# A change to a kernel

A Trainium2 kernel in raw Bass. Each change is traced through the code before it is run; then its result is given, and at the end why.

## The inputs

From the reference program:

~~~python
D_MODEL = 1024
BATCH = 1
SEQ = 512
DEPTH = 1
CHUNK = 64
HEAD_DIM = 64
D_A = 384
HEADS_A = D_A // HEAD_DIM
D_B = 256
HEADS_B = D_B // HEAD_DIM
D_C = 384
HEADS_C = D_C // HEAD_DIM
D_MIX = D_A + D_B + D_C
IN_COLS = 2 * D_A + 3 * D_B + 2 * D_C
CONV_A_WIDTH = 31
CONV_B_WIDTH = 3
SG_BLOCK = 128
PEER_HEADS = 8
D_KEY = 256
N_KEYS = 128
N_EXPERTS = N_KEYS * N_KEYS
TOPK = 16
PEER_BLOCK = 128
PLE_DIM = 256
EPS = 1e-6
D_MIX_2 = D_MODEL
SB_HEADS = 8
SB_HEAD_DIM = 64
SB_WIDTH = SB_HEADS * SB_HEAD_DIM
POOL_WINDOWS = (2, 4, 8, 16)
POOL_GROUPS = len(POOL_WINDOWS)
POOL_WIDTH = D_MIX_2 - SB_WIDTH
POOL_GROUP_DIM = POOL_WIDTH // POOL_GROUPS
IN_PROJ_COLS = 3 * SB_WIDTH + POOL_WIDTH
Q_BLOCK = 128
N_MEM = 256
MEM_HEADS = 4
MEM_HEAD_DIM = D_MODEL // MEM_HEADS
N_EXPERTS_2 = 32
TOP_K = 4
D_FF = D_MODEL
SWIGLU_LIMIT = 7.0
SWIGLU_ALPHA = 1.702
MOE_BLOCK = 128
RMS_EPS = 1e-5
_drawn_inputs = setup_inputs
def setup_inputs(seed=0):
    out = dict(first_inputs(seed))
    for name, value in second_inputs(seed + 1).items():
        if name != "x":
            out[name + "_2"] = value
    return out
def setup_inputs(seed=0):
    import zlib
    import numpy as np
    out = dict(_drawn_inputs(seed))
    spreads = {}
    factors = {'ln_c_b': 2.682,
     'g_mem_q_2': 2.695,
     'b_expert_in_2': 8.0,
     'b_expert_out_2': 8.0,
     'ln_a_b': 2.706,
     'g_ple': 2.695,
     'g_ffn': 3.083}
    for name, (base, spread) in spreads.items():
        noise = np.random.default_rng([zlib.crc32(name.encode()), seed]).standard_normal(out[name].shape)
        drawn = base * np.exp(spread * noise) if base else spread * noise
        out[name] = jnp.asarray(drawn.astype(out[name].dtype))
    for name, factor in factors.items():
        out[name] = (out[name] * factor).astype(out[name].dtype)
    return out
~~~

## The kernel

This version passes the check below. Parts that the changes do not touch are left out, as marked.

~~~python
from contextlib import ExitStack
from itertools import chain
import numpy as np
import concourse.bass as bass
from concourse import mybir
ALU = mybir.AluOpType
ACT = mybir.ActivationFunctionType
F32 = mybir.dt.float32
BF16 = mybir.dt.bfloat16
F16 = mybir.dt.float16
I32 = mybir.dt.int32
U32 = mybir.dt.uint32
AX = mybir.AxisListType.X
P = 128
S = 512
D = 1024
NT = S // P
# ... lines 18 to 25 left out
PH = 8
NK = 128
TOPK = 16
# ... lines 29 to 36 left out
NE = 32
EK = 4
FF = 1024
EPS1, EPS2 = 1e-6, 1e-5
CHUNK = 4096
NOVER = 29
NBO = 32
# ... lines 44 to 46 left out
def capacity(p):
    return 64 + 32 * (p < 16) + 32 * (p < 3) + 32 * (p == NE - 1)
LONG = (3, 4, 5, 0, 6, 7, 8, 1, 9, 10, 11, 2, 12, 13, 14)
ORDER = [NE - 1] + [p for i, p in enumerate(LONG) for p in (p, 16 + i)]
# ... lines 51 to 97 left out
def build(nc, t, out):
    ctx = ExitStack()
    with ctx:
# ... lines 101 to 106 left out
        tok = arena[:, 4 * CHUNK:5 * CHUNK].rearrange("p (t d) -> p t d", t=NT)
# ... lines 108 to 115 left out
        bank = ctx.enter_context(nc.psum_tensor("banks", [P, 8, NC], F32))
        def const(name, lo=0, hi=None):
            o, w = _C[name]
            return cst[:, o + lo:o + (w if hi is None else hi)]
# ... lines 120 to 126 left out
        pe_done = sem("pe_done")
        dve_done = sem("dve_done")
# ... lines 129 to 137 left out
        def steps(eng, labels):
            s = Steps(at[eng], labels)
            at[eng] = s.end()
            return s
# ... lines 142 to 149 left out
        nth = [place[0:i + 1].count(place[i]) for i in range(len(chunks))]
        def chunk_view(i):
            _, k, n = chunks[i]
# ... lines 153 to 156 left out
        def wait_chunk(eng, i):
            eng.wait_ge(chunk_in[place[i]], 16 * nth[i])
        def over(x, n, p=P):
            return x.rearrange("p (g o) -> p g o", o=1).to_broadcast([p, x.shape[1], n])
        class Projection:
# ... lines 162 to 176 left out
            def product(self, eng, i, n):
# ... lines 178 to 184 left out
                mm.then_inc(pe_done, 1)
            def turn(self, eng, i):
                eng.wait_ge(dve_done, self.dv["scale", i])
                for n in range(2):
# ... lines 189 to 191 left out
                    mm.then_inc(pe_done, 1)
            def square(self, eng, i):
# ... lines 194 to 196 left out
                nc.scalar.activation(stat[:, 8 + i:9 + i], stat[:, i:i + 1], ACT.Sqrt, scale=1.0 / D,
                                     bias=const("eps", self.eps_col, self.eps_col + 1)).then_inc(act_done, 1)
            def add(self, eng, i, n):
                eng.wait_ge(pe_done, self.pe["p", i, n])
# ... lines 201 to 209 left out
            def out(self, eng, i):
                for n in range(2):
                    eng.wait_ge(pe_done, self.pe["t", i, n])
                    nc.vector.tensor_copy(self.dstT[:, 4 * n:4 * n + 4, i * P:(i + 1) * P],
                                          bank[:, self.turns[i][n], :].rearrange("p (k m) -> p k m", k=4)).then_inc(dve_done, 1)
        def region(lo, n):
            return X[:, lo:lo + n]
# ... lines 217 to 242 left out
        dvl = []
# ... lines 244 to 248 left out
        dv = steps("dve", dvl)
        with nc.Block() as block:
            @block.sync
            def _(sp):
# ... lines 253 to 260 left out
            def _(eng):
                for i in range(NT):
                    eng.wait_ge(x_in[i], 16)
                    nc.scalar.activation(tok[:, i, :], h[:, i, :], ACT.Square, accum_out=stat[:, i:i + 1]).then_inc(act_done, 1)
# ... lines 265 to 267 left out
                    nc.scalar.activation(stat[:, 4 + i:5 + i], stat[:, i:i + 1], ACT.Sqrt, scale=1.0 / D,
                                         bias=const("eps", 0, 1)).then_inc(act_done, 1)
            @block.vector
            def _(eng):
                gain = param("g_mix")
                for i in range(NT + 1):
                    if i < NT:
# ... lines 275 to 278 left out
                        nc.vector.tensor_scalar(tok[:, i, :], h[:, i, :], rstd, None, ALU.mult).then_inc(dve_done, 1)
                    if i == 1:
                        eng.wait_ge(param_in, 16)
                    if i:
                        for hf in range(2):
                            eng.wait_ge(pe_done, pe["t", i - 1, hf])
                            nc.vector.tensor_tensor(aT[:, 4 * hf:4 * hf + 4, (i - 1) * P:i * P],
                                                    bank[:, 2 * (i - 1) + hf, :].rearrange("p (k m) -> p k m", k=4),
                                                    over(gain[:, 4 * hf:4 * hf + 4], P), ALU.mult).then_inc(dve_done, 1)
            @block.tensor
            def _(eng):
                for i in range(NT):
                    eng.wait_ge(dve_done, dv["scale", i])
                    for hf in range(2):
# ... lines 293 to 295 left out
                        mm.then_inc(pe_done, 1)
# ... lines 297 to 311 left out
        dv = steps("dve", [("pad", c) for c in range(TA)] + [("glu", c) for c in range(TA)]
                   + [x for k in range(WA) for x in V_LN.get(k, []) + [("tap", k, c) for c in range(TA)]]
                   + [("am", 0), ("am", 1), ("ar", 0), ("as", 0), ("u1", 0), ("u2", 0)] + [("u1", 1, i) for i in range(TC)] + [("u2", 1)]
                   + [("ar", 1, 0), ("ar", 1, 1), ("as", 1, 0), ("ar", 1, 2), ("as", 1, 1), ("as", 1, 2)])
# ... lines 316 to 328 left out
        def mixer_sync(sp):
# ... lines 330 to 334 left out
            for c in range(5):
                sp.wait_ge(pe_done, pe["z", max(j for j in range(NJ) if jobs[j][0] == c)])
                load_chunk(sp, C_IN + c + 4)
            projection.sync(sp)
            sp.wait_ge(pe_done, pe["mix", TC - 1])
            sp.wait_ge(dve_done, dv["tap", WA - 1, TA - 1])
            sp.dma_start(keysT[:, :, :], t["sub_keys_T"][:, :, :]).then_inc(late_in, 16)
        def mixer_scalar(eng):
            for j, (_, _, c, tt) in enumerate(jobs):
                eng.wait_ge(pe_done, pe["z", j])
# ... lines 345 to 359 left out
            eng.wait_ge(pe_done, pe["av", 0])
            nc.scalar.activation(zT[:, VAL:VAL + TA, FIRST], bank[:, 3, 0:TA * P].rearrange("p (c m) -> p c m", c=TA), ACT.Sqrt,
                                 bias=const("eps", 0, 1)).then_inc(act_done, 1)
# ... lines 363 to 370 left out
            for c in range(TA):
                eng.wait_ge(pe_done, pe["av", 1, c])
                nc.scalar.activation(zT[:, VAL + c, OTHERS], bank[:, 4 + c, 0:S - P], ACT.Sqrt,
                                     bias=const("eps", 0, 1)).then_inc(act_done, 1)
# ... lines 375 to 377 left out
        def mixer_vector(eng):
            def v_norm(k):
                if k == 19:
# ... lines 381 to 385 left out
                    nc.vector.tensor_tensor(v24, v24, over(m24, HD), ALU.subtract).then_inc(dve_done, 1)
# ... lines 387 to 389 left out
                if k == 25:
# ... lines 391 to 393 left out
                    nc.vector.tensor_tensor(v24, v24, over(r24, HD), ALU.mult).then_inc(dve_done, 1)
# ... lines 395 to 420 left out
            eng.wait_ge(pe_done, pe["am"])
# ... lines 422 to 427 left out
            eng.wait_ge(pe_done, pe["mix", TC - 1])
# ... lines 429 to 453 left out
        def mixer_tensor(eng):
            for j, (c, col, ch, tt) in enumerate(jobs):
# ... lines 456 to 467 left out
                mm.then_inc(pe_done, 1)
            def mix(i):
# ... lines 470 to 475 left out
                mm.then_inc(pe_done, 1)
# ... lines 477 to 480 left out
            mm.then_inc(pe_done, 1)
# ... lines 482 to 488 left out
            mm.then_inc(pe_done, 1)
# ... lines 490 to 492 left out
            for c in range(TA):
                nc.tensor.matmul(bank[:, 4 + c, 0:S - P], const("bones"), zT[:, GATE + c, OTHERS], start=True, stop=True).then_inc(pe_done, 1)
        def mixer_gpsimd(eng):
# ... lines 496 to 505 left out
            for k in range(WB):
                for c in range(TB):
                    w = param("conv_b_w", c * WB + k, c * WB + k + 1)
                    eng.tensor_scalar(dst[k][:, c, :], yb_in[:, c, k:k + S], w, None, ALU.mult).then_inc(pool_done, 1)
# ... lines 510 to 518 left out
        GK = PH * TOPK
        PAIR = 2
        HALF = P // 2
        BLOCK = P // 4
        HT = GK // 2
# ... lines 524 to 548 left out
        hot = region(o + 512, 2 * TOPK * TOPK)
        spare3 = sb("spare3", [P, 3 * D // 2])
        cand = spare3[:, 992:992 + TOPK * TOPK]
        which = spare3[:, 1248:1248 + TOPK]
# ... lines 553 to 586 left out
        for tt in range(NT):
# ... lines 588 to 652 left out
        for i, (pair, _, rest) in enumerate(Q_PAIRS):
# ... lines 654 to 712 left out
        LAST = PASSES - 1
# ... lines 714 to 807 left out
        mx, nmx, rs, ri = ([stat[:, 96 + 8 * i:104 + 8 * i]] + [stat[:, 66 + 4 * i:70 + 4 * i]] * LAST for i in range(4))
        POOL_AT = 1
        pel, acl, dvl, pol = [], [], [], []
# ... lines 811 to 994 left out
        for tt in range(NT):
# ... lines 996 to 1216 left out
        def early_pe(eng, s):
# ... lines 1218 to 1273 left out
            def squares(name, ks):
                for k in ks:
# ... lines 1276 to 1278 left out
                    mm = nc.tensor.matmul(bank[:, b, 0:WS[s]], const("ones"), sqs[s][k], start=k % 4 == 0, stop=k % 4 == 3)
# ... lines 1280 to 1393 left out
        def early_act(eng, s):
# ... lines 1395 to 1418 left out
            def softplus(g):
# ... lines 1420 to 1427 left out
                nc.scalar.activation(x, x, ACT.Ln, bias=const("ones", 0, 1)).then_inc(mid_act, did("act", ("ln", s, g)))
# ... lines 1429 to 1472 left out
            for n, name in enumerate(("psum", "ssum")):
                eng.wait_ge(*when("pe", (name, s)))
                nc.scalar.activation(dev[s][n], bank[:, placed_in[name, s], 0:WS[s]], ACT.Sqrt, scale=1.0 / S,
                                     bias=const("eps", 1, 2)).then_inc(mid_act, did("act", (name[0] + "sd", s)))
# ... lines 1477 to 1617 left out
        def softmax_dve(eng, s):
            for j in range(2 * len(TILES[s])):
# ... lines 1620 to 1622 left out
                nc.vector.tensor_reduce(mx[s][:, 2 * j:2 * j + 2], of_k(bank[:, placed_in[use], :], 2), AX, ALU.max)\
                  .then_inc(mid_dve, did("dve", ("mx", s, j)))
                eng.wait_ge(*when("dve", ("mx", s, j)))
                nc.vector.tensor_scalar(nmx[s][:, 2 * j:2 * j + 2], mx[s][:, 2 * j:2 * j + 2], -SCALE, None, ALU.mult)\
                  .then_inc(mid_dve, did("dve", ("ng", s, j)))
        def shares_dve(eng, s):
# ... lines 1629 to 1633 left out
            for j in range(n):
                pr = prob[s][:, j // 2, j % 2 * 2:j % 2 * 2 + 2, :]
                nc.vector.tensor_tensor(pr, pr, over(ri[s][:, 2 * j:2 * j + 2], NMEM), ALU.mult).then_inc(mid_dve, did("dve", ("p", s, j)))
# ... lines 1637 to 1681 left out
        with nc.Block() as block:
            @block.sync
            def _(sp):
                mixer_sync(sp)
                sp.wait_ge(dve_done, projection.dv["scale", NT - 1])
                sp.dma_start(xn_dram[P:S, :].rearrange("(t p) d -> p t d", p=P), rows[:, 1:NT, :]).then_inc(rows_out, 16)
# ... lines 1688 to 1696 left out
            def _(eng):
                mixer_gpsimd(eng)
                between = Aside(chain(mid_gpsimd(eng, 0), mid_gpsimd(eng, 1)))
                for tt in range(NT):
                    for k in range(GK):
# ... lines 1702 to 1708 left out
                        elif place_of[n] in (0, 1):
                            eng.wait_ge(pe_done, projection.pe["p", 3, 0])
                        elif place_of[n] in (2, 3, 5):
                            eng.wait_ge(pe_done, projection.pe["p", 3, 1])
# ... lines 1713 to 1725 left out
            def _(eng):
                def find(tt, hd):
# ... lines 1728 to 1764 left out
                    nc.vector.tensor_tensor(hot3, over(cf, TOPK), iota16, ALU.is_equal).then_inc(top, 1)
                    yield
                    eng.wait_ge(top, at_["hot"])
# ... lines 1768 to 1774 left out
                    if tt:
                        nth = (tt - 1) * PH + hd
                        if nth:
                            eng.wait_ge(index_spread, 16 * nth)
                        nc.vector.scalar_tensor_tensor(out=which, in0=ef[:, 0:TOPK], scalar=float(NK), in1=ef[:, TOPK:2 * TOPK],
# ... lines 1780 to 1784 left out
                    for q in range(4):
                        g, lo = q // 2, q % 2
                        src = slice(g * HALF, (g + 1) * HALF)
                        nc.vector.scalar_tensor_tensor(out=spread[lo * HALF:(lo + 1) * HALF, :, g], in0=ef[src, lo * 8:lo * 8 + 8],
                                                       scalar=float(NK), in1=ef[src, TOPK + lo * 8:TOPK + lo * 8 + 8],
                                                       op0=ALU.mult, op1=ALU.add).then_inc(top, 1)
                        yield
                def weigh(tt, h0, h1):
# ... lines 1793 to 1800 left out
                    if tt:
                        part = ce[:, h0:h1, :]
                        nc.vector.tensor_tensor(part, part, over(sm[:, PH + h0:PH + h1], TOPK), ALU.mult).then_inc(top, 1)
# ... lines 1804 to 1806 left out
                    for q in range(4):
                        g, lo = q // 2, q % 2
                        src = slice(g * HALF, (g + 1) * HALF)
                        nc.vector.tensor_tensor(spread[lo * HALF:(lo + 1) * HALF, :, :, g], ce[src, h0:h1, lo * 8:lo * 8 + 8],
                                                over(sm[src, PH + h0:PH + h1], 8, HALF), ALU.mult).then_inc(top, 1)
# ... lines 1812 to 1831 left out
                nc.vector.tensor_tensor(ident4, const("iota", 0, BLOCK), const("emod", 0, BLOCK), ALU.is_equal).then_inc(ident2_ok, 1)
# ... lines 1833 to 1841 left out
                for _ in range(length(START[0])):
# ... lines 1843 to 1851 left out
                for _ in opening:
# ... lines 1853 to 1856 left out
                for tt in range(NT):
                    for k in range(GK):
# ... lines 1859 to 1871 left out
                        for _ in range(steps_by(n + 1) - steps_by(n)):
# ... lines 1873 to 1881 left out
            def _(eng):
                def exponentials(item):
                    _, tt, h0, h1 = item
# ... lines 1885 to 1909 left out
                for g in range(2, AHEAD + 1):
# ... lines 1911 to 1914 left out
                    if g == 2:
                        eng.wait_ge(pe_done, projection.pe["p", 3, 1])
# ... lines 1917 to 1932 left out
                def spread_out():
                    heads, nth = 0, 0
# ... lines 1935 to 1989 left out
            def _(eng):
# ... lines 1991 to 2053 left out
                for pair in range(NT * GK // PAIR):
# ... lines 2055 to 2059 left out
                    for half in range(2):
                        for g in range(PAIR):
                            if tt:
                                lo, width = (2 * (k // HT) + g + 2 * half) % 4 * BLOCK, BLOCK
                                first, last = k % HT == 0, k % HT == HT - PAIR
                            else:
                                lo, width = g * HALF, HALF
                                first, last = k == 0, k == GK - PAIR
                            mm = nc.tensor.matmul(bank[lo:lo + width, sum_bank[tt] + half, :], diag[:, (n + g) % NDIAG, 0:width],
                                                  places[place_of[n + g]][:, D + half * NC:D + (half + 1) * NC],
                                                  start=first, stop=last, skip_group_check=True)
# ... lines 2071 to 2077 left out
        lgT = region(o, P)
        o += P
        lg = region(o, NT * NE).rearrange("p (t e) -> p t e", t=NT)
# ... lines 2081 to 2085 left out
        tf = region(o, NT * 8).rearrange("p (t k) -> p t k", t=NT)
        o += NT * 8
        oh, oh2 = (extra[:, lo:lo + NT * EK * NE].rearrange("p (t k e) -> p t k e", t=NT, k=EK) for lo in (384, 896))
        Mf = region(o, NT * NE).rearrange("p (t e) -> p t e", t=NT)
        o += NT * NE
        M = region(o, NT * NE // 2).bitcast(BF16).rearrange("p (t e) -> p t e", t=NT)
        o += NT * NE // 2
        lt16 = region(o, P // 2).bitcast(BF16)
        ones16 = region(o + P // 2, P // 2).bitcast(BF16)
# ... lines 2095 to 2105 stand in the diff
        o += NE * NE
        key, pos, cntf, cape, spare, nb2, bend2, bst2 = (region(o + i * NE, NE) for i in range(8))
        o += 8 * NE
        oge = region(o, NE * MAXO).rearrange("p (e j) -> p e j", e=NE)
        o += NE * MAXO
        NPAIR = NT * EK
        rsel, psel, caps, beyond, rowa, r2, r64, q2, b2sel, base1, base2, gap = (region(o + i * NPAIR, NPAIR) for i in range(12))
# ... lines 2113 to 2118 stand in the diff
        gk = small(0, NPAIR)
        srow = small(16, NPAIR, I32)
        posf = small(32, NE)
        expert_at = small(64, NE, I32)
        slots = small(96, NE, I32)
        blk2f = small(128, NBO + 1)
        blk2 = small(161, NBO + 1, I32)
        slots2 = small(194, NBO + 1, I32, 64)
        hot = sb("hot", [3 * NE, NE], BF16)
# ... lines 2128 to 2142 left out
        parts = [[(0, 64)] + ([(64, capacity(p) - 64)] if capacity(p) > 64 else []) for p in ORDER]
        pieces = [sum(nrows // 32 for x in parts[0:i] for _, nrows in x[1:]) for i in range(NE + 1)]
        seconds = [sum(len(x) - 1 for x in parts[0:i]) for i in range(NE + 1)]
# ... lines 2146 to 2170 left out
        def placed(s, c):
            return SLOTS[(6 * s + c) % 9]
        def loads(s, c):
            return 16 * ((6 * s + c) // 9 + 1)
# ... lines 2175 to 2190 stand in the diff
            with eng.Fori(0, NBO // BATCH) as batch:
                with eng.If(batch * BATCH < n):
                    with eng.Fori(0, BATCH) as i:
                        b = batch * BATCH + i
# ... lines 2195 to 2201 left out
        with nc.Block() as block:
            @block.sync
            def _(sp):
                for s, p in enumerate(ORDER):
                    if s == 0:
                        e6 = 0
                    else:
# ... lines 2209 to 2215 stand in the diff
                        if i == 5:
                            sp.wait_ge(pool_done, po["midc"])
                        if i == 7:
                            sp.wait_ge(rows_in, 16)
                        if i == 8:
                            sp.wait_ge(pe_done, pe["slots2"])
# ... lines 2222 to 2233 left out
                for i in range(3):
                    sp.wait_ge(w_loaded[i], 16 * 22)
                for c in range(6):
                    sp.wait_ge(w_loaded[placed(NE, c)], n * 16 + loads(NE, c) - 16)
# ... lines 2238 to 2245 stand in the diff
                    eng.indirect_dma_start(xg[0:cap, :], None, moe_dram, bass.IndirectOffsetOnAxis(ap=slots[0:cap, p:p + 1], axis=0))\
                       .then_inc(rows_in, 16)
                eng.wait_ge(dve_done, dv["slots2"])
                def body(b):
                    eng.wait_ge(x_t, b * 2 + 2 * NE)
                    eng.sem_inc(pool_turn, 1)
                    eng.tensor_copy(curs[:, :], slots2[:, bass.ds(b, 1)]).then_inc(curs_ready, 1)
# ... lines 2253 to 2258 left out
            def _(eng):
# ... lines 2260 to 2264 left out
                mm.then_inc(pe_done, 1)
                eng.wait_ge(dve_done, dv["lgT"])
                nc.tensor.transpose(bank[:, 1, 0:P], lgT, ident).then_inc(pe_done, 1)
                eng.wait_ge(dve_done, dv["M"])
                for j in range(NT):
                    mm = nc.tensor.matmul(bank[:, 2, 0:NE], ones16, M[:, j, :], start=j == 0, stop=j == NT - 1)
                mm.then_inc(pe_done, 1)
                for tt in range(NT):
                    for j in range(tt + 1):
# ... lines 2274 to 2283 stand in the diff
                        yield slice(n * nrows, (n + 1) * nrows), n * width, width
                def transpose_rows(cap, i):
                    for k in range(4):
                        mm = nc.tensor.transpose(bank[:, XB + i, k * P:k * P + cap], xg[0:cap, (4 * i + k) * P:(4 * i + k + 1) * P],
# ... lines 2288 to 2316 left out
                for i in range(2):
                    transpose_rows(capacity(ORDER[0]), i)
                for s, p in enumerate(ORDER):
                    w = [slot(placed(s, c)) for c in range(6)]
                    one_hot = hot[:, p:p + 1].to_broadcast([3 * NE, 64])
                    nth = [s + 1, seconds[s] + 1]
                    last = len(parts[s]) - 1
                    eng.wait_ge(x_e, 2 * s + 2)
# ... lines 2325 to 2330 stand in the diff
                            mm = into(b_[i], r0, nrows, c, w[c])
                            if i == last:
# ... lines 2333 to 2339 stand in the diff
                                                      start=c2 == 0, stop=c2 == NPAIR - 1)
                            mm.then_inc(pe_done, 1)
                    if s + 1 < NE:
                        eng.wait_ge(rows_in, 16 * (s + 2))
                        transpose_rows(capacity(ORDER[s + 1]), 0)
                    if s == 0:
                        eng.wait_ge(dve_done, dv["slots2"])
                    eng.wait_ge(act_ok[0], 2 * s + 1)
                    transpose_act(0, 0)
                    if s + 1 < NE:
                        transpose_rows(capacity(ORDER[s + 1]), 1)
# ... lines 2351 to 2360 left out
                    else:
                        eng.wait_ge(act_ok[1], pieces[s + 1])
                        for q in range(parts[s][1][1] // 32):
# ... lines 2364 to 2369 left out
                    if last:
                        nrows = parts[s][1][1]
# ... lines 2372 to 2401 left out
            def _(eng):
                eng.wait_ge(dve_done, dv["tsub"])
                nc.scalar.activation(tv[:, :, EK:2 * EK], tv[:, :, EK:2 * EK], ACT.Exp).then_inc(act_done, 1)
                def copy_rows(cap, count):
                    eng.wait_ge(x_t, count)
                    nc.scalar.activation(xT[:, 4:8, 0:cap], bank[:, XB + 1, :].rearrange("p (k m) -> p k m", k=4)[:, :, 0:cap],
                                         ACT.Copy).then_inc(x_e, 1)
                def sigmoid(i, nrows, nth):
                    width = D * nrows // P
                    eng.wait_ge(gate_ok[i], nth)
                    nc.scalar.activation(act_[i][:, 0:width], gsb_[i][:, 0:width], ACT.Sigmoid, scale=1.702).then_inc(sig_ok[i], 1)
                def copy_act(i, q, nth):
                    eng.wait_ge(h_t[i], nth)
                    nc.scalar.activation(piece(hT[i], q), piece(bank[:, HB[q], :], q), ACT.Copy).then_inc(h_e[i], 1)
                def store(i, nrows, nth, row):
                    width = D * nrows // P
                    eng.wait_ge(y_done[i], nth)
                    nc.scalar.activation(ysb[i][:, 0:width], bank[:, YB[i], 0:width], ACT.Copy).then_inc(y_out[i], 1)
                    eng.wait_ge(y_out[i], nth)
# ... lines 2421 to 2424 left out
                copy_rows(capacity(ORDER[0]), 2)
                for s, p in enumerate(ORDER):
                    nth = [s + 1, seconds[s] + 1]
                    for i, (_, nrows) in enumerate(parts[s]):
                        sigmoid(i, nrows, nth[i])
                    for q in range(2):
                        copy_act(0, q, 2 * s + q + 1)
                    if s + 1 < NE:
                        copy_rows(capacity(ORDER[s + 1]), 2 * (s + 2))
                    if len(parts[s]) > 1:
                        for q in range(parts[s][1][1] // 32):
                            copy_act(1, q, pieces[s] + q + 1)
                    for i, (r0, nrows) in enumerate(parts[s]):
                        store(i, nrows, nth[i], p * P + r0)
                def body(b):
                    copy_rows(64, b * 2 + 2 * (NE + 1))
# ... lines 2441 to 2445 left out
                eng.wait_ge(y_st[1], sum(16 * P // x[1][1] for x in parts if len(x) > 1))
# ... lines 2447 to 2449 left out
            def _(eng):
                def V(ins):
                    ins.then_inc(dve_done, 1)
                def copy_rows(cap, count):
                    eng.wait_ge(x_t, count)
                    nc.vector.tensor_copy(xT[:, 0:4, 0:cap], bank[:, XB, :].rearrange("p (k m) -> p k m", k=4)[:, :, 0:cap])\
                      .then_inc(x_e, 1)
                def chosen(x):
                    return x.to_broadcast([P, NT, EK, NE])
                def per_pair(x):
                    return x.rearrange("p t k e -> p (t k) e")
                def line(x, a, n):
# ... lines 2462 to 2467 stand in the diff
                eng.wait_ge(pe_done, pe["lg"])
                V(nc.vector.tensor_tensor(lg, bank[:, 1, 0:NT * NE].rearrange("p (t e) -> p t e", t=NT), over_t(br[:, :]), ALU.add))
                eng.wait_ge(dve_done, dv["lg"])
                for i in range(NT):
                    V(nc.vector.max(tv[:, i, :], lg[:, i, :]))
                for i in range(NT):
                    eng.wait_ge(dve_done, dv["mx", i])
                    V(nc.vector.max_index(ti[:, i, :], tv[:, i, :], lg[:, i, :]))
                eng.wait_ge(dve_done, dv["ix", NT - 1])
                V(nc.vector.tensor_copy(tf, ti))
                V(nc.vector.tensor_tensor(tv[:, :, EK:2 * EK], tv[:, :, 0:EK], tv[:, :, 0:1].to_broadcast([P, NT, EK]), ALU.subtract))
                eng.wait_ge(dve_done, dv["tf"])
                for i in range(NT):
                    V(nc.vector.tensor_tensor(oh[:, i, :, :], over(tf[:, i, 0:EK], NE), over_t(const("iota", 0, NE)), ALU.is_equal))
                eng.wait_ge(dve_done, dv["oh", NT - 1])
# ... lines 2483 to 2489 stand in the diff
                eng.wait_ge(dve_done, dv["key"])
# ... lines 2491 to 2500 stand in the diff
                eng.wait_ge(dve_done, dv["rsel"])
                V(nc.vector.tensor_tensor(oh2, oh, chosen(pos.rearrange("p (t o e) -> p t o e", t=1, o=1)), ALU.mult))
                eng.wait_ge(dve_done, dv["selp"])
                V(nc.vector.tensor_reduce(psel, per_pair(oh2), AX, ALU.add))
                def capacities(out, p_, n):
                    V(nc.vector.tensor_scalar(out, p_, 15.5, None, ALU.is_lt))
                    eng.wait_ge(dve_done, dv["cap1", n])
                    V(nc.vector.scalar_tensor_tensor(out=out, in0=p_, scalar=2.5, in1=out, op0=ALU.is_lt, op1=ALU.add))
                    eng.wait_ge(dve_done, dv["cap2", n])
                    V(nc.vector.scalar_tensor_tensor(out=out, in0=p_, scalar=NE - 1.5, in1=out, op0=ALU.is_gt, op1=ALU.add))
                    eng.wait_ge(dve_done, dv["cap3", n])
                    V(nc.vector.tensor_scalar(out, out, 32.0, 64.0, ALU.mult, ALU.add))
                    eng.wait_ge(dve_done, dv["cap4", n])
                eng.wait_ge(dve_done, dv["psel"])
                capacities(caps, psel, 0)
# ... lines 2516 to 2521 stand in the diff
                eng.wait_ge(dve_done, dv["poseq"])
# ... lines 2523 to 2530 stand in the diff
                V(nc.vector.tensor_reduce(posf[:, :], grid, AX, ALU.add))
                eng.wait_ge(dve_done, dv["eat"])
# ... lines 2533 to 2538 stand in the diff
                V(nc.vector.tensor_scalar(spare, spare, 1.0 / 64, None, ALU.mult))
                eng.wait_ge(dve_done, dv["spare64"])
                V(nc.vector.tensor_tensor(oge, over(spare, MAXO), line(const("iota", 0, MAXO), NE, MAXO), ALU.is_gt))
# ... lines 2542 to 2544 left out
                V(nc.vector.tensor_tensor_scan(out=bend2, data0=const("ones", 0, NE), data1=nb2, initial=0.0, op0=ALU.mult, op1=ALU.add))
                eng.wait_ge(dve_done, dv["bend2"])
                V(nc.vector.tensor_tensor(bst2, bend2, nb2, ALU.subtract))
                V(nc.vector.tensor_copy(live2[:, :], bend2[:, NE - 1:NE]))
                eng.wait_ge(dve_done, dv["bst2"])
# ... lines 2550 to 2556 stand in the diff
                eng.wait_ge(dve_done, dv["r64"])
                V(nc.vector.tensor_tensor(qge, over(r64, MAXO - 1), line(const("iota", 1, MAXO), NPAIR, MAXO - 1), ALU.is_ge))
                eng.wait_ge(dve_done, dv["qge"])
# ... lines 2560 to 2564 left out
                V(nc.vector.tensor_tensor(rowhot2, line(const("iota", 0, 64), NPAIR, 64), over(r2, 64), ALU.is_equal))
                eng.wait_ge(dve_done, dv["blk2s"])
                V(nc.vector.tensor_tensor(blkhot2, line(const("iota", 0, NBO), NPAIR, NBO), over(b2sel, NBO), ALU.is_equal))
                eng.wait_ge(dve_done, dv["blkeq"])
                bh4 = blkhot2.rearrange("p (t k) b -> p t (k b)", t=NT)
                V(nc.vector.tensor_tensor(bh4, bh4, over(const("tok"), EK * NBO), ALU.mult))
                V(nc.vector.scalar_tensor_tensor(out=base1, in0=psel, scalar=float(P), in1=rsel, op0=ALU.mult, op1=ALU.add))
                V(nc.vector.scalar_tensor_tensor(out=base2, in0=b2sel, scalar=64.0, in1=r2, op0=ALU.mult, op1=ALU.add))
                eng.wait_ge(dve_done, dv["base2"])
                V(nc.vector.scalar_tensor_tensor(out=gap, in0=base2, scalar=float(OVER_AT), in1=base1, op0=ALU.add, op1=ALU.subtract))
                eng.wait_ge(dve_done, dv["gap"])
                V(nc.vector.tensor_tensor(gap, gap, beyond, ALU.mult))
                eng.wait_ge(dve_done, dv["gap2"])
                V(nc.vector.tensor_tensor(base1, base1, gap, ALU.add))
                eng.wait_ge(dve_done, dv["frow"])
                V(nc.vector.tensor_copy(srow[:, :], base1))
                V(nc.vector.tensor_tensor(grid, line(bend2, NBO, NE), over(const("iota", 0, NBO), NE), ALU.is_le))
# ... lines 2582 to 2584 left out
                V(nc.vector.tensor_scalar(blk2f[:, 0:NBO], blk2f[:, 0:NBO], float(NE - 1), None, ALU.min))
# ... lines 2586 to 2592 left out
                V(nc.vector.tensor_tensor(gk[:, :].rearrange("p (t k) -> p t k", t=NT), tv[:, :, EK:2 * EK],
                                          over(gsum[:, NT:2 * NT], EK), ALU.mult))
                def clip_gate(i, nrows, nth):
                    width = D * nrows // P
                    eng.wait_ge(gate_done[i], nth)
                    nc.vector.tensor_scalar(gsb_[i][:, 0:width], bank[:, GB[i], 0:width], 7.0, None, ALU.min).then_inc(gate_ok[i], 1)
                def gated(i, nrows, nth):
                    width = D * nrows // P
                    eng.wait_ge(sig_ok[i], nth)
                    nc.vector.tensor_tensor(act_[i][:, 0:width], act_[i][:, 0:width], gsb_[i][:, 0:width], ALU.mult).then_inc(mul_ok[i], 1)
                def activate(i, pieces, nth, before_, stored_before):
                    eng.wait_ge(up_done[i], nth)
                    eng.wait_ge(mul_ok[i], nth)
# ... lines 2606 to 2609 left out
                        eng.wait_ge(up_ok[i], before_ + (q + 1))
                        nc.vector.scalar_tensor_tensor(out=a, in0=u, scalar=1.0, in1=a, op0=ALU.add, op1=ALU.mult).then_inc(act_ok[i], 1)
                stored = [0, 0]
                for s, p in enumerate(ORDER):
# ... lines 2614 to 2624 stand in the diff
                    if s + 1 < NE:
                        copy_rows(capacity(ORDER[s + 1]), 2 * s + 3)
                def body(b):
                    copy_rows(64, b * 2 + (2 * NE + 1))
                    eng.wait_ge(y_done[0], b + NE)
                    nc.vector.tensor_scalar(hot2[:, :], cst[0:3 * NE, _C["emod"][0]:_C["emod"][0] + 64],
                                            blk2f[0:3 * NE, bass.ds(b, 1)], None, ALU.is_equal).then_inc(hot2_ready, 1)
                    clip_gate(0, 64, b + (NE + 1))
                    gated(0, 64, b + (NE + 1))
# ... lines 2634 to 2638 left out
        dv = steps("dve", [x for tt in range(NT) for x in [("add", tt, k) for k in range(EK)]
                           + ([("rstd", tt - 1), ("scale", tt - 1)] if tt else [])] + [("rstd", NT - 1), ("scale", NT - 1)])
        ac = steps("act", [x for tt in range(NT) for x in (("sq", tt), ("sd", tt))])
        at["row"] += 16
        row_at = at["row"]
        with nc.Block() as block:
            @block.gpsimd
            def _(eng):
# ... lines 2647 to 2654 left out
            def _(eng):
                def scale(tt):
# ... lines 2657 to 2660 left out
                    nc.vector.scalar_tensor_tensor(out=tok[:, tt, :], in0=h[:, tt, :], scalar=rstd, in1=grow[:, :],
# ... lines 2662 to 2675 left out
            def _(eng):
                for tt in range(NT):
                    eng.wait_ge(dve_done, dv["add", tt, EK - 1])
                    nc.scalar.activation(tok[:, tt, :], h[:, tt, :], ACT.Square, accum_out=stat[:, tt:tt + 1])\
                      .then_inc(act_done, 1)
                    eng.wait_ge(act_done, ac["sq", tt])
                    nc.scalar.activation(stat[:, 4 + tt:5 + tt], stat[:, tt:tt + 1], ACT.Sqrt, scale=1.0 / D,
                                         bias=const("eps", 1, 2)).then_inc(act_done, 1)
            @block.sync
            def _(sp):
                sp.dma_start(grow[:, :], t["g_final_2"].rearrange("(o d) -> o d", o=1).to_broadcast([P, D]))\
                  .then_inc(row_in, 16)
                for tt in range(NT):
                    sp.wait_ge(dve_done, dv["scale", tt])
                    sp.dma_start(out[0, tt * P:(tt + 1) * P, :], tok[:, tt, :]).then_inc(stored, 16)
# ... lines 2691 to 2697 left out
def kernel(**inputs):
# ... lines 2699 to 2703 left out
    parts = {
# ... lines 2705 to 2713 left out
    arrays["params"] = np.ascontiguousarray(np.concatenate([parts[n] for n in _Q], axis=1))
# ... lines 2715 to 2733 left out
    out = nc.dram_tensor("out_0", (1, S, D), F32, kind="ExternalOutput").ap()
# ... lines 2735 to 2737 left out
~~~

## The check

Each version is built for the chip and then run in the instruction-level simulator with its race detector on. The run must end, and the outputs must be finite and agree with the reference within bounds. A version can fail by a data race, a semaphore race, a deadlock, NaN or inf, wrong values, a read of memory that it has not written, or a refusal by the build. The simulator fills memory that was never written with NaN and refuses most reads of bytes that still belong to an earlier tile.

## Change 1, to the kernel above

~~~diff
--- before.py
+++ after.py
@@ -2095,11 +2095,13 @@
         o += P
         R = region(o, NT * NE).rearrange("p (t e) -> p t e", t=NT)
         o += NT * NE
+        rowhot_at = o
         rowhot = region(o, NT * EK * P // 2).bitcast(F16).rearrange("p (c r) -> p c r", c=NT * EK)
         o += NT * EK * P // 2
         poshot = region(o, NT * EK * NE // 2).bitcast(F16).rearrange("p (c b) -> p c b", c=NT * EK)
         o += NT * EK * NE // 2
         rowhot2 = extra[:, 1408:1408 + NT * EK * 32].bitcast(F16).rearrange("p (c r) -> p c r", c=NT * EK)
+        blkhot2_at = o
         blkhot2 = region(o, NT * EK * NBO // 2).bitcast(F16).rearrange("p (c b) -> p c b", c=NT * EK)
         o += NT * EK * NBO // 2
         grid = region(o, NE * NE).rearrange("p (a b) -> p a b", a=NE)
@@ -2113,6 +2115,10 @@
         o += 12 * NPAIR
         qge = extra[:, 288:288 + NPAIR * (MAXO - 1)].rearrange("p (c j) -> p c j", c=NPAIR)
         gsum = stat[:, 32:32 + 2 * NT]
+        FIRST_ROWS = capacity(NE - 1)
+        firsthot = region(rowhot_at, NT * FIRST_ROWS // 2).bitcast(F16).rearrange("p (t r) -> p t r", t=NT)
+        tok16 = region(blkhot2_at, NT * NE // 2).bitcast(F16).rearrange("p (t e) -> p t e", t=NT)
+        first = gap[:, 0:NT]
         assert o <= CHUNK
         def small(lo, n, dt=F32, rows_=P):
             return extra[0:rows_, lo:lo + n] if dt == F32 else extra[0:rows_, lo:lo + n].bitcast(dt)
@@ -2175,16 +2181,16 @@
         def after(eng, sem_, count):
             if not isinstance(count, int) or count > 0:
                 eng.wait_ge(sem_, count)
-        dvl = ["ones16", "lt16", "lgT", "lg"] + [("mx", i) for i in range(NT)] + [("ix", i) for i in range(NT)] + ["tf", "tsub"]
-        dvl += [("oh", i) for i in range(NT)] + ["Mf", "M", "key", "cntf", "above", "pos"]
-        dvl += ["R", "selr", "rsel", "selp", "psel", ("cap1", 0), ("cap2", 0), ("cap3", 0), ("cap4", 0), "beyond", "rowa", "rowhot", "poseq", "poshot"]
-        dvl += ["eqp", "slots", "eqe", "eat", "eati", "hot"]
+        dvl = ["ones16", "lt16", "tok16", "lgT", "lg"] + [("mx", i) for i in range(NT)] + [("ix", i) for i in range(NT)] + ["tf", "tsub"]
+        dvl += [("oh", i) for i in range(NT)] + ["Mf", "M", "R", "first1", "first2", "firsthot", "key", "cntf", "above", "pos", "slots0"]
+        dvl += ["selr", "rsel", "selp", "psel", ("cap1", 0), ("cap2", 0), ("cap3", 0), ("cap4", 0), "beyond", "rowa", "rowhot", "poseq", "poshot"]
+        dvl += ["eqp", "eqe", "eat", "eati", "hot", "slots"]
         dvl += [("cap1", 1), ("cap2", 1), ("cap3", 1), ("cap4", 1), "spare", "spare64", "oge", "nb2", "bend2", "bst2", "live2", "selb", "b2sel", "r2",
                 "r64", "qge", "q2", "row2", "blk2s", "rowhot2", "blkeq", "blkhot2", "base1", "base2", "gap", "gap2", "frow", "srow",
                 "cmpb", "blk2f", "blk2m", "blk2", "esum", "erec", "gk", "slots2"]
         dv = steps("dve", dvl)
         ac = steps("act", ["exp"])
-        pe = steps("pe", ["lgT", "lg", "cnt", "rank", "slots", "slots2"])
+        pe = steps("pe", ["lgT", "lg", "cnt", "rank", "slots0", "slots", "slots2"])
         ew = t["expert_w"]
         def each_extra(eng, body):
             n = eng.value_load(live2[0:1, 0:1], min_val=0, max_val=NOVER)
@@ -2209,7 +2215,7 @@
                         if s == 1:
                             sp.wait_ge(dve_done, dv["eati"])
                         e6 = sp.value_load(expert_at[0:1, p:p + 1], min_val=0, max_val=NE - 1) * 6
-                    for c in range(6):
+                    for c in ((0, 1, 3, 4, 2, 5) if s == 1 else range(6)):
                         i = 6 * s + c
                         if i < AHEAD_W:
                             continue
@@ -2238,8 +2244,10 @@
                     sp.sem_inc(all_loaded, 1)
             @block.gpsimd
             def _(eng):
-                eng.wait_ge(dve_done, dv["slots"])
+                eng.wait_ge(dve_done, dv["slots0"])
                 for s, p in enumerate(ORDER):
+                    if s == 1:
+                        eng.wait_ge(dve_done, dv["slots"])
                     if s:
                         eng.wait_ge(x_t, 2 * s)
                     cap = capacity(p)
@@ -2274,10 +2282,15 @@
                         mm = nc.tensor.matmul(bank[:, 3, tt * NE:(tt + 1) * NE], lt16 if j == tt else ones16,
                                               M[:, j, :], start=j == 0, stop=j == tt)
                 mm.then_inc(pe_done, 1)
-                eng.wait_ge(dve_done, dv["poshot"])
-                for c in range(NPAIR):
-                    mm = nc.tensor.matmul(bank[:, 4, 0:NE], rowhot[:, c, :], poshot[:, c, :], start=c == 0, stop=c == NPAIR - 1)
+                eng.wait_ge(dve_done, dv["firsthot"])
+                for tt in range(NT):
+                    mm = nc.tensor.matmul(bank[0:FIRST_ROWS, 5, 0:NE], firsthot[:, tt, :], tok16[:, tt, :], start=tt == 0, stop=tt == NT - 1)
                 mm.then_inc(pe_done, 1)
+                def row_lists():
+                    eng.wait_ge(dve_done, dv["poshot"])
+                    for c in range(NPAIR):
+                        mm = nc.tensor.matmul(bank[:, 4, 0:NE], rowhot[:, c, :], poshot[:, c, :], start=c == 0, stop=c == NPAIR - 1)
+                    mm.then_inc(pe_done, 1)
                 def tiles(nrows):
                     width = D * nrows // P
                     for n in range(P // nrows):
@@ -2325,6 +2338,8 @@
                     for c in range(4):
                         b_, col, done = ((GB, 0, gate_done), (UB, FF, up_done))[c // 2]
                         eng.wait_ge(w_loaded[placed(s, c)], loads(s, c))
+                        if s == 0 and c == 1:
+                            eng.wait_ge(dve_done, dv["hot"])
                         for i, (r0, nrows) in enumerate(parts[s]):
                             if c == 2 and i == 1:
                                 after(eng, y_out[1], seconds[s])
@@ -2333,7 +2348,9 @@
                                 mm.then_inc(w_used[c], 1)
                             if c % 2:
                                 bias(b_[i], nrows, col, one_hot).then_inc(done[i], 1)
-                        if s == 0 and c == 1:
+                        if s == 0 and c == 0:
+                            row_lists()
+                        if s == 0 and c == 3:
                             eng.wait_ge(dve_done, dv["blkhot2"])
                             for c2 in range(NPAIR):
                                 mm = nc.tensor.matmul(bank[0:64, 5, 0:NBO], rowhot2[:, c2, :], blkhot2[:, c2, :],
@@ -2462,6 +2479,7 @@
                     return x.rearrange("p (o n) -> p o n", o=1).to_broadcast([P, a, n])
                 V(nc.vector.tensor_copy(ones16, const("ones")))
                 V(nc.vector.tensor_copy(lt16, const("lt")))
+                V(nc.vector.tensor_copy(tok16, over(const("tok"), NE)))
                 eng.wait_ge(pe_done, pe["lgT"])
                 V(nc.vector.tensor_copy(lgT, bank[:, 0, 0:P]))
                 eng.wait_ge(late_in, r_at)
@@ -2483,7 +2501,14 @@
                 V(nc.vector.tensor_reduce(Mf, oh.rearrange("p t k e -> p t e k"), AX, ALU.add))
                 eng.wait_ge(dve_done, dv["Mf"])
                 V(nc.vector.tensor_copy(M, Mf))
-                eng.wait_ge(pe_done, pe["cnt"])
+                eng.wait_ge(pe_done, pe["rank"])
+                V(nc.vector.tensor_copy(R, bank[:, 3, 0:NT * NE].rearrange("p (t e) -> p t e", t=NT)))
+                eng.wait_ge(dve_done, dv["R"])
+                V(nc.vector.scalar_tensor_tensor(out=first, in0=Mf[:, :, 0], scalar=-float(S), in1=R[:, :, 0], op0=ALU.mult, op1=ALU.add))
+                eng.wait_ge(dve_done, dv["first1"])
+                V(nc.vector.tensor_scalar(first, first, float(S), None, ALU.add))
+                eng.wait_ge(dve_done, dv["first2"])
+                V(nc.vector.tensor_tensor(firsthot, line(const("iota", 0, FIRST_ROWS), NT, FIRST_ROWS), over(first, FIRST_ROWS), ALU.is_equal))
                 cnt = bank[:, 2, 0:NE]
                 V(nc.vector.scalar_tensor_tensor(out=key, in0=cnt, scalar=float(NE), in1=const("rev"), op0=ALU.mult, op1=ALU.add))
                 V(nc.vector.tensor_copy(cntf, cnt))
@@ -2491,10 +2516,8 @@
                 V(nc.vector.tensor_tensor(grid, line(key, NE, NE), over(key, NE), ALU.is_gt))
                 eng.wait_ge(dve_done, dv["above"])
                 V(nc.vector.tensor_reduce(pos, grid, AX, ALU.add))
-                eng.wait_ge(dve_done, dv["pos"])
-                eng.wait_ge(pe_done, pe["rank"])
-                V(nc.vector.tensor_copy(R, bank[:, 3, 0:NT * NE].rearrange("p (t e) -> p t e", t=NT)))
-                eng.wait_ge(dve_done, dv["R"])
+                eng.wait_ge(pe_done, pe["slots0"])
+                V(nc.vector.tensor_copy(slots[0:FIRST_ROWS, NE - 1:NE], bank[0:FIRST_ROWS, 5, 0:1]))
                 V(nc.vector.tensor_tensor(oh2, oh, chosen(R.rearrange("p t (o e) -> p t o e", o=1)), ALU.mult))
                 eng.wait_ge(dve_done, dv["selr"])
                 V(nc.vector.tensor_reduce(rsel, per_pair(oh2), AX, ALU.add))
@@ -2516,6 +2539,7 @@
                 V(nc.vector.tensor_tensor(beyond, rsel, caps, ALU.is_ge))
                 eng.wait_ge(dve_done, dv["beyond"])
                 V(nc.vector.scalar_tensor_tensor(out=rowa, in0=beyond, scalar=float(S), in1=rsel, op0=ALU.mult, op1=ALU.add))
+                copy_rows(capacity(ORDER[0]), 1)
                 eng.wait_ge(dve_done, dv["rowa"])
                 V(nc.vector.tensor_tensor(rowhot, line(const("iota"), NPAIR, P), over(rowa, P), ALU.is_equal))
                 V(nc.vector.tensor_tensor(poshot, line(const("iota", 0, NE), NPAIR, NE), over(psel, NE), ALU.is_equal))
@@ -2523,8 +2547,6 @@
                 ph4 = poshot.rearrange("p (t k) b -> p t (k b)", t=NT)
                 V(nc.vector.tensor_tensor(ph4, ph4, over(const("tok"), EK * NE), ALU.mult))
                 V(nc.vector.tensor_tensor(grid, line(pos, NE, NE), over(const("iota", 0, NE), NE), ALU.is_equal))
-                eng.wait_ge(pe_done, pe["slots"])
-                V(nc.vector.tensor_copy(slots[:, :], bank[:, 4, 0:NE]))
                 eng.wait_ge(dve_done, dv["eqp"])
                 V(nc.vector.tensor_tensor(grid, grid, line(const("iota", 0, NE), NE, NE), ALU.mult))
                 eng.wait_ge(dve_done, dv["eqe"])
@@ -2533,6 +2555,8 @@
                 V(nc.vector.tensor_copy(expert_at[:, :], posf[:, :]))
                 V(nc.vector.tensor_scalar(hot[:, :], posf[0:3 * NE, :], cst[0:3 * NE, _C["emod"][0]:_C["emod"][0] + 1], None,
                                           ALU.is_equal))
+                eng.wait_ge(pe_done, pe["slots"])
+                V(nc.vector.tensor_copy(slots[:, 0:NE - 1], bank[:, 4, 0:NE - 1]))
                 capacities(cape, pos, 1)
                 V(nc.vector.tensor_tensor(spare, cntf, cape, ALU.subtract))
                 eng.wait_ge(dve_done, dv["spare"])
@@ -2550,7 +2574,6 @@
                 V(nc.vector.tensor_tensor(oh2, oh, chosen(bst2.rearrange("p (t o e) -> p t o e", t=1, o=1)), ALU.mult))
                 eng.wait_ge(dve_done, dv["selb"])
                 V(nc.vector.tensor_reduce(b2sel, per_pair(oh2), AX, ALU.add))
-                copy_rows(capacity(ORDER[0]), 1)
                 V(nc.vector.tensor_tensor(r2, rsel, caps, ALU.subtract))
                 eng.wait_ge(dve_done, dv["r2"])
                 V(nc.vector.tensor_scalar(r64, r2, 1.0 / 64, None, ALU.mult))
@@ -2614,11 +2637,11 @@
                     nth = [s + 1, seconds[s] + 1]
                     for i, (_, nrows) in enumerate(parts[s]):
                         clip_gate(i, nrows, nth[i])
+                    for i, (_, nrows) in enumerate(parts[s]):
+                        gated(i, nrows, nth[i])
                     if s == 0:
                         eng.wait_ge(pe_done, pe["slots2"])
                         V(nc.vector.tensor_copy(slots2[:, 0:NBO], bank[0:64, HB[0], 0:NBO]))
-                    for i, (_, nrows) in enumerate(parts[s]):
-                        gated(i, nrows, nth[i])
                     for i, (_, nrows) in enumerate(parts[s]):
                         activate(i, nrows // 32, nth[i], 2 * s if i == 0 else pieces[s], stored[i])
                         stored[i] += 16 * P // nrows
~~~

### Trace

1. The hunks in order.
- Layout: `rowhot_at` and `blkhot2_at` record offsets; `firsthot` (F16, [P, 4, FIRST_ROWS]) aliases `rowhot`, `tok16` (F16, [P, 4, 32]) aliases `blkhot2`, `first` is `gap[:, 0:4]`.
- Labels: `dvl` gains tok16, first1, first2, firsthot, slots0; R and slots move; `pe` gains slots0.
- Sync: for s == 1 the weight chunks load in order 0, 1, 3, 4, 2, 5.
- GpSimd: the first gather waits on `dv["slots0"]`, s == 1 on `dv["slots"]`.
- PE: new matmuls into bank 5; the bank 4 matmuls become `row_lists()`, run after s = 0, c = 0; a wait on `dv["hot"]` at c = 1; the slots2 matmuls (bank 5) move from c = 1 to c = 3.
- DVE: the new chain; `eng.wait_ge(dve_done, dv["pos"])` and the `pe["cnt"]` wait are removed; `copy_rows` and the `slots` copy move; the `slots2` copy follows `gated`.

2. Shape. `capacity(31)` = 64 + 0 + 0 + 32 = 96, so FIRST_ROWS = 96. `firsthot` takes 4·96/2 = 192 words of the 1024 of `rowhot`; `tok16` takes 64 of the 256 of `blkhot2`. The matmul has K = 128, M = 96, N = 32, both operands F16, output at partition 0. No space is added.

3. Do the labels match the issue order? DVE issues ones16, lt16, tok16, lgT, lg, 4 mx, 4 ix, tf, tsub, 4 oh, Mf, M, R, first1, first2, firsthot, key, cntf, above, pos, slots0, selr, rsel, selp, psel, four caps, beyond, rowa, rowhot, poseq, poshot, eqp, eqe, eat, eati, hot, slots. `copy_rows` increments `x_e`, not `dve_done`. This equals `dvl`. PE increments `pe_done` for lgT, lg, cnt, rank, slots0, slots (c = 0), slots2 (c = 3), equal to the new list.

4. The removed `pe["cnt"]` wait. The new `eng.wait_ge(pe_done, pe["rank"])` asks for a higher count on the same semaphore. The Trainium skill, PSUM page, states that matmuls complete in program order, so bank 2 is complete when `key` reads it.

5. The removed `dv["pos"]` wait. `pos` is written by `tensor_reduce(pos, grid, ...)` and first read by the selp product. Before that stand `wait_ge(dve_done, dv["selr"])` and `dv["rsel"]`, both counts above `dv["pos"]`. `R` is covered by its own wait before first1. `first1` reads `Mf`, waited on before `M`. Closed by those waits.

6. Aliases. `firsthot` is read by the slots0 matmuls; DVE waits `pe["slots0"]` before the `slots` column copy, and writes `rowhot` and `blkhot2` later, so both overwrites follow the PE reads. PE's wait `dv["firsthot"]` is above `dv["tok16"]`. `gap` is rewritten far later. `tok16` is now written near the top of the DVE stream, before any PE wait; what the previous block kept in that part of `X` is left out, but `ones16` and `lt16` are written into `X` at the same point and a new `nc.Block()` begins there.

7. Values of the first row list. `first` = R − 512·Mf + 512 for expert column 0: the rank for chosen tokens, at least 512 otherwise. `firsthot` is one-hot on rank < 96; the matmul yields the token number per row. This presumes position 31 is expert 0; the sync line `if s == 0: e6 = 0` loads expert 0 for ORDER[0] = 31, consistent with that, although `const("rev")` is left out. The gather reads `slots[0:96, 31:32]`, exactly what slots0 writes. Positions 0 to 30 come from `slots[:, 0:NE - 1]` behind `dv["slots"]`.

8. Cycle check. PE: slots0, transposes of the first rows (gather behind `dv["slots0"]`), `x_e` ≥ 2. DVE's `copy_rows(…, 1)` after rowa needs `x_t` ≥ 1, which needs only slots0; ScalarE's copy needs `dv["tsub"]` and `x_t` ≥ 2. PE runs c = 0, then `row_lists` waits poshot, which DVE issues without further PE waits. c = 1 waits hot, issued before DVE's `pe["slots"]` wait. At c = 3 PE waits blkhot2, which needs only `pe["slots"]`. DVE `clip_gate` and `gated` for s = 0 need `gate_done` (c = 1) and the sigmoid, then `pe["slots2"]`. PE's wait on `rows_in` 32 needs `dv["slots"]` and `x_t` ≥ 2. No cycle among these.

9. Sync. At s = 1, i runs 6, 7, 9, 10, 8, 11; the `pe["slots2"]` wait at i = 8 comes later in the queue. slots2 needs chunks 0 to 3 of s = 0 only. `placed(1, 3)` = SLOTS[0], `loads(1, 3)` = 32: the second load on that slot's semaphore, behind `w_used` waits that are left out. Each slot keeps its own count whatever the order. `pe["slots2"]` presumably frees `rowhot2` or `blkhot2` under slot 8; i = 7 waits `rows_in` 16. Which slots overlay the region holding `rowhot`, `poshot` is left out; `pe["slots2"]` is above `pe["slots"]`, so slot 8 stays behind `row_lists`. Slot 7 formerly followed `pe["slots"]` through the first gather; now it follows only slots0. What slot 7 overlays is not printed; the gather's source `moe_dram` suggests an unrelated hazard, and the point stays open.

10. Banks. The passing code reads slots2 from `bank[0:64, HB[0], …]` after writing bank 5, so HB[0] = 5. Bank 5 is written by slots0, read by DVE, then written at c = 3 behind `dv["blkhot2"]`, above `dv["slots0"]`. `transpose_act(0, 0)` follows `dv["slots2"]`. Closed for bank 5.

11. Bank 4. `row_lists` now writes it after the first `transpose_rows` and after c = 0, and DVE reads it at label slots. Does the expert loop use bank 4? The loop names XB, XB + 1, GB[0..1], UB[0..1], HB[0..1], YB[0..1]: ten names on eight banks, with `after(eng, y_out[1], seconds[s])` before c = 2, i = 1 showing sharing between UB[1] and YB[1]. So bank 4 very probably carries one of them; the assignments are left out. Among the cases:
- XB or XB + 1: `row_lists` follows `x_e` ≥ 2, and the next transpose follows `rows_in` 32, which follows `dv["slots"]`. Ordered.
- GB: `start=True` would clear the bits of an open gate group, and c = 1 is ordered only after hot, before the slots read. A fault.
- UB: c = 2 writes it having waited on DVE only up to `dv["hot"]`; the slots copy is the next label, unordered with that write. A race. Chunk 2's load does not depend on `dv["slots"]` in the printed lines.
- HB[1]: first written after `dv["slots2"]`. Ordered. With HB[0] = 5, a pair such as (5, 4) or XB = 4 with XB + 1 = 5 is possible; the latter fits step 10, since transposes into bank 5 follow `rows_in` 16, which follows `dv["slots0"]`, but the s + 1 transpose i = 1 comes right after `transpose_act(0, 0)`, which writes HB[0], which makes it unlikely.
The printed lines do not decide among them.

12. Earlier first transposes. They now follow `dv["slots0"]` only. DVE's reads of banks 0 to 3 (lgT, lg, R, key, cntf) all carry lower counts, so the gather's wait orders them. ScalarE's `copy_rows` on XB + 1 and DVE's on XB are different banks. `hot` for the gate bias was formerly covered through the late `copy_rows`; the new wait at c = 1 restores it.

13. Weighing. Labels, aliases, removed waits and the wait graph close on printed lines. Two points rest on unprinted lines: the owner of bank 4 and the overlay of slot 7; either would show as a data race. No printed line shows a fault. The riskiest new access is the bank 5 matmul reading `firsthot` and `tok16` under `rowhot` and `blkhot2`, closed by `eng.wait_ge(pe_done, pe["slots0"])`. The forecast is a pass, with a race as the main risk.

Verdict before the run: it passes the check (chance of passing: 62 in 100).

### Result

The version passed the check.

## Why change 1 passed

A near version failed with a data race:

~~~text
RaceCondition: Single-core race (core 0)
READ(hot) without proper synchronization with prior op WRITE(hot) which is DVE instruction #1889, but this READ is only synchronized with DVE instructions through #1884.
Prior Instruction I-21852 : DVE TensorScalarPtr out=[dt.bfloat16@hot_set:[[32, 96], [1, 32]]] in=[dt.float32@extra_set+32:[[2560, 96], [1, 32]], dt.float32@cst_set+900:[[1254, 96], [1, 1]]] op0=AluOpType.is_equal reverse0=False op1=AluOpType.bypass reverse1=False apply_transpose=False is_tensor_scalar_addr=False is_scalar_tensor_tensor=False is_tensor_tensor_scan=False negate_second_output=False  update:S[dve_done]++1
[cut]
~~~

From that version to this one:

~~~diff
--- before.py
+++ after.py
@@ -2339,4 +2339,6 @@
                         b_, col, done = ((GB, 0, gate_done), (UB, FF, up_done))[c // 2]
                         eng.wait_ge(w_loaded[placed(s, c)], loads(s, c))
+                        if s == 0 and c == 1:
+                            eng.wait_ge(dve_done, dv["hot"])
                         for i, (r0, nrows) in enumerate(parts[s]):
                             if c == 2 and i == 1:
~~~

The most fragile place is the gate bias matmul at s = 0, c = 1, `bias(b_[i], nrows, col, one_hot)`, where `one_hot` is a view of `hot`, which VectorE writes at label "hot". In the earlier kernel `copy_rows(capacity(ORDER[0]), 1)` stood after that write, so TensorE's `eng.wait_ge(x_e, 2 * s + 2)` also ordered the read. The change moves that `copy_rows` up to just after "rowa", so `x_e` no longer covers `hot`. The latest VectorE wait left before the bias is `dv["poshot"]` in `row_lists()`, five labels short: eqp, eqe, eat, eati, hot.

The line `eng.wait_ge(dve_done, dv["hot"])` under `if s == 0 and c == 1:` closes that gap. The near version lacks exactly these two lines. Its message reports a READ of `hot` synchronized with DVE only through #1884 against the WRITE at #1889; the difference of five matches poshot to hot. The reader is cut from the message and is likely the bias matmul.

The rule comes from the Trainium skill, "Trainium Architecture — The Big Picture": engines run independently and synchronize only through semaphores, so a read on another engine needs a wait from which the write's completion follows, here one that reaches the writer's increment or, as `x_e` did, the increment of a later VectorE instruction. Without it a chip could read `hot` before it is written (not run).

The trace in hindsight. Step 12 held the deciding check: `hot` lost its cover when `copy_rows` moved and regained it at c = 1. Step 13 ranked the aliased bank 5 matmul as the riskiest access instead; the near run points to `hot`. One clause of step 9 is false: the load at i = 7 does not follow only slots0, since the printed `sp.wait_ge(dve_done, dv["eati"])` at s == 1 also precedes it. The point that this load no longer follows `pe["slots"]` stands, because eati now comes before slots in `dvl`. Steps 6, 7, 9 and 11 rested on left-out lines: the earlier contents under `tok16`, `const("rev")`, the overlay of slot 7 and the owner of bank 4; step 10 inferred HB[0] = 5. The pass shows that the race detector found no conflict on bank 4 or slot 7 and that the row list gives values within bounds, in the simulator only.

To carry over. When a producer step whose semaphore another engine waits on is moved earlier in its queue, list every write it used to follow and check that each cross-engine reader of those writes still has a wait whose count reaches them.
